# A change to a kernel

A Trainium2 kernel in Tile. Each change is traced through the code before it is run; then its result is given, and at the end why.

## The inputs

From the reference program:

~~~python
D_MODEL = 1024
BATCH = 1
SEQ = 1024
DEPTH = 1
GRID_W = 64
MEM_LEN = 256
BRANCH_W = D_MODEL // 2
N_BRANCH = 3
DN_HEADS = 4
DN_HEAD_DIM = BRANCH_W // DN_HEADS
DN_CHUNK = 64
CONV_W = 5
CONV_PAD = CONV_W // 2
ATT_HEADS = 8
ATT_KV_HEADS = 2
ATT_GROUP = ATT_HEADS // ATT_KV_HEADS
ATT_HEAD_DIM = BRANCH_W // ATT_HEADS
ROPE_AXIS_DIM = ATT_HEAD_DIM // 2
ROPE_PAIRS = ROPE_AXIS_DIM // 2
ROPE_THETA = 10000.0
Q_BLOCK = 128
X_HEADS = 4
X_HEAD_DIM = BRANCH_W // X_HEADS
D_FF = 4 * D_MODEL
EPS = 1e-6
DN_QKV_COLS = 3 * BRANCH_W
DN_Z_COLS = BRANCH_W
DN_BETA_COLS = 2 * DN_HEADS
DN_ALPHA_COLS = 2 * DN_HEADS
ATT_Q_COLS = ATT_HEADS * ATT_HEAD_DIM
ATT_KV_COLS = ATT_KV_HEADS * ATT_HEAD_DIM
X_Q_COLS = X_HEADS * X_HEAD_DIM
GATE_COLS = N_BRANCH * D_MODEL
IN_SPLITS = (DN_QKV_COLS, DN_Z_COLS, DN_BETA_COLS, DN_ALPHA_COLS, ATT_Q_COLS, ATT_KV_COLS, ATT_KV_COLS, X_Q_COLS, GATE_COLS)
IN_COLS = sum(IN_SPLITS)
_drawn_inputs = setup_inputs
def setup_inputs(seed: int = 0) -> dict:
    key = jax.random.key(seed)
    ks = jax.random.split(key, 20)
    f32 = jnp.float32
    def normal(k, shape, scale):
        return jax.random.normal(k, shape, f32) * scale
    def gain(k, shape):
        return 1.0 + 0.02 * jax.random.normal(k, shape, f32)
    x = normal(ks[0], (BATCH, SEQ, D_MODEL), 1.0)
    mem = normal(ks[1], (BATCH, MEM_LEN, D_MODEL), 1.0)
    mix_norm_w = gain(ks[2], (DEPTH, D_MODEL))
    w_in = normal(ks[3], (DEPTH, D_MODEL, IN_COLS), D_MODEL ** -0.5)
    dn_conv_w = normal(ks[4], (DEPTH, CONV_W, DN_QKV_COLS), CONV_W ** -0.5)
    dn_a_log = jnp.log(jax.random.uniform(ks[5], (DEPTH, 2, DN_HEADS), f32, 1.0, 16.0))
    dt = jnp.exp(jax.random.uniform(ks[6], (DEPTH, 2, DN_HEADS), f32, math.log(1e-3), math.log(1e-1)))
    dn_dt_bias = dt + jnp.log(-jnp.expm1(-dt))
    dn_norm_w = gain(ks[7], (DEPTH, DN_HEAD_DIM))
    q_norm_w = gain(ks[8], (DEPTH, ATT_HEAD_DIM))
    k_norm_w = gain(ks[9], (DEPTH, ATT_HEAD_DIM))
    mem_norm_w = gain(ks[10], (DEPTH, D_MODEL))
    w_mem_kv = normal(ks[11], (DEPTH, D_MODEL, 2 * X_HEADS * X_HEAD_DIM), D_MODEL ** -0.5)
    w_branch = normal(ks[12], (DEPTH, N_BRANCH, BRANCH_W, D_MODEL), BRANCH_W ** -0.5)
    w_out = normal(ks[13], (DEPTH, D_MODEL, D_MODEL), D_MODEL ** -0.5)
    ffn_norm_w = gain(ks[14], (DEPTH, D_MODEL))
    w_up = normal(ks[15], (DEPTH, D_MODEL, D_FF), D_MODEL ** -0.5)
    w_down = normal(ks[16], (DEPTH, D_FF, D_MODEL), D_FF ** -0.5)
    final_norm_w = gain(ks[17], (D_MODEL,))
    return {"x": x, "mem": mem, "mix_norm_w": mix_norm_w, "w_in": w_in, "dn_conv_w": dn_conv_w,
            "dn_a_log": dn_a_log, "dn_dt_bias": dn_dt_bias, "dn_norm_w": dn_norm_w,
            "q_norm_w": q_norm_w, "k_norm_w": k_norm_w, "mem_norm_w": mem_norm_w, "w_mem_kv": w_mem_kv,
            "w_branch": w_branch, "w_out": w_out, "ffn_norm_w": ffn_norm_w, "w_up": w_up,
            "w_down": w_down, "final_norm_w": final_norm_w}
def setup_inputs(seed=0):
    import zlib
    import numpy as np
    out = dict(_drawn_inputs(seed))
    spreads = {}
    factors = {'mix_norm_w': 4.882,
     'dn_norm_w': 8.0,
     'q_norm_w': 8.0,
     'k_norm_w': 8.0,
     'mem_norm_w': 8.0,
     'ffn_norm_w': 3.286,
     'final_norm_w': 2.863}
    for name, (base, spread) in spreads.items():
        noise = np.random.default_rng([zlib.crc32(name.encode()), seed]).standard_normal(out[name].shape)
        drawn = base * np.exp(spread * noise) if base else spread * noise
        out[name] = __import__('jax').numpy.asarray(drawn.astype(out[name].dtype))
    for name, factor in factors.items():
        out[name] = (out[name] * factor).astype(out[name].dtype)
    return out
~~~

## The kernel

This version passes the check below. Parts that the changes do not touch are left out, as marked.

~~~python
from contextlib import ExitStack
from itertools import chain
import numpy as np
import concourse.bass as bass
import concourse.tile as tile
from concourse import mybir
F32 = mybir.dt.float32
F32R = mybir.dt.float32r
AF = mybir.ActivationFunctionType
ALU = mybir.AluOpType
AX = mybir.AxisListType
PSUM = bass.MemoryType.PSUM
DRAM = bass.MemoryType.DRAM
D = 1024
S = 1024
P = 128
EPS = 1e-6
# ... lines 18 to 24 stand in the diff
CB_N = 7 * 128
def constants():
    r = np.arange(128)
    half, i = r // 64, r % 64
    ca = np.zeros((128, CA_N), np.float32)
    ca[:, CA_ID:CA_ID + 128] = np.eye(128)
    ca[r, CA_ID64 + i] = 1.0
    c = np.arange(64)
    cb = np.zeros((7, 128, 128), np.float32)
    for y in range(2):
        bwd = ((half + y) % 2)[:, None]
        keep = np.where(bwd == 1, c[None, :] <= i[:, None], c[None, :] >= i[:, None])
        ca[:, CA_MA + y * 64:CA_MA + (y + 1) * 64] = np.where(keep, 0.0, NEG)
        ca[:, CA_SG + y] = np.where(bwd[:, 0] == 1, 1.0, -1.0)
        same = half[:, None] == half[None, :]
        tri = np.where(bwd == 1, i[:, None] >= i[None, :], i[:, None] <= i[None, :]) & same
        cb[y] = tri
        cb[2 + y] = np.concatenate([tri[:, 64:], tri[:, :64]], axis=1)
    ca[:, CA_MX:CA_MX + 64] = np.where(c[None, :] <= i[:, None], 0.0, NEG)
    cb[4] = half[:, None] == half[None, :]
    cb[5] = (half == 0)[:, None]
    cb[6] = (half == 1)[:, None]
    m = np.arange(8)
    chunk = np.where(half[:, None] == 0, m[None, :], 15 - m[None, :])
    pos = np.stack([chunk, np.broadcast_to(i[:, None], (128, 8))], axis=2).astype(np.float32)
    inv = (np.float32(10000.0) ** (-np.arange(16, dtype=np.float32) / np.float32(16))).astype(np.float32)
# ... lines 51 to 55 left out
def bc(ap, axis, n):
    a = ap.unsqueeze(axis)
    shape = list(a.shape)
    shape[axis] = n
    return a.broadcast_to(shape)
class TensorE:
    def __init__(self, tc):
        self.tc, self.pin = tc, False
    def _put(self, ins):
        return self.tc.keep_in_program_order(ins) if self.pin else ins
    def matmul(self, *a, **k):
        return self._put(self.tc.nc.tensor.matmul(*a, **k))
    def transpose(self, *a, **k):
        return self._put(self.tc.nc.tensor.transpose(*a, **k))
def hybrid_block(tc, x, mem, mix_norm_w, w_in, dn_conv_w, dn_a_log, dn_dt_bias, dn_norm_w, q_norm_w, k_norm_w,
                 mem_norm_w, w_mem_kv, w_branch, w_out, ffn_norm_w, w_up, w_down, final_norm_w, ca_d, cb_d, rope_d,
                 out, dbg=None):
    nc = tc.nc
    pe, act, dve, gp = TensorE(tc), nc.scalar, nc.vector, nc.gpsimd
    def ld(out, in_):
        if out.dtype == F32R:
            out = out.bitcast(F32)
        if in_.dtype == F32R:
            in_ = in_.bitcast(F32)
        return nc.sync.dma_start(out=out, in_=in_)
    dbg = dbg or {}
    top = ExitStack()
    def pool(st, name, bufs=1, space=None, side=None):
# ... lines 84 to 91 left out
    dram = pool(top, "dram", space=DRAM)
    con = pool(top, "con")
    cor = pool(top, "cor", side="right")
    sml = pool(top, "sml", bufs=4)
    wst = pool(top, "wst", bufs=2)
    gp.memset(con.tile([P, 24], F32, name="pad_l"), 0.0)
    gp.memset(cor.tile([P, 8], F32, name="pad_r"), 0.0)
    ca = con.tile([P, CA_N], F32, name="ca")
    ident = ca[:, CA_ID:CA_ID + 128]
# ... lines 101 to 105 left out
    gp.memset(mhalf, -0.5)
    def rsq(o, i, scale, bias, eng=None):
        n = list(i.shape)
        t = sml.tile([P, 64], F32, name="rsq_t", tag="rsq_t")
# ... lines 110 to 112 left out
        (eng or dve).tensor_scalar(out=tv, in0=i, scalar1=float(scale), scalar2=float(bias), op0=ALU.mult, op1=ALU.add)
        gp.tensor_tensor(out=o, in0=tv, in1=mv, op=ALU.pow)
    def split(hi, lo, src, eng=None):
        act.copy(out=hi, in_=src)
        (eng or dve).tensor_tensor(out=lo, in0=src, in1=hi.bitcast(F32), op=ALU.subtract)
    early, wlo = [False], [None]
    def wunit(src, kt, cols, at=None):
        at = at or (lambda n: wst.tile([P, kt, cols], F32R, name=n, tag=n))
        raw = wst.tile([P, kt, cols], F32, name="w_raw", tag="w_raw")
        hi, lo = at("w_hi"), at("w_lo")
        with tc.high_priority() if early[0] else ExitStack():
            ld(out=raw, in_=src.rearrange("(k p) c -> p k c", p=P))
            split(hi, lo, raw, wlo[0])
        return hi, lo
    def gemm_steps(ps, pairs):
        n = len(pairs)
        for i, (lh, ll, rh, rl) in enumerate(pairs):
            pe.matmul(ps, lhsT=lh, rhs=rh, start=i == 0, stop=False)
            yield
            pe.matmul(ps, lhsT=lh, rhs=rl, start=False, stop=False)
            yield
            pe.matmul(ps, lhsT=ll, rhs=rh, start=False, stop=i == n - 1)
            yield
    def gemm(ps, pairs):
        for _ in gemm_steps(ps, pairs):
            pass
    def ld_rows(t, ap, m, c=slice(None), store=False):
        for h, j in enumerate((m, 15 - m)):
            a, b = t[h * 64:(h + 1) * 64, c], ap[j * 64:(j + 1) * 64, c]
            ld(out=b if store else a, in_=a if store else b)
    def dump(name, src):
        if name in dbg:
            ld(out=dbg[name], in_=src)
    g_d = [[dram.tile([P, S], F32, name=f"g_d{b}_{m}") for m in range(8)] for b in range(3)]
    mk_d = dram.tile([2, P, 4, 256], F32, name="mk_d")
    mv_d = dram.tile([2, P, 4, 2, P], F32, name="mv_d")
    qT_d = dram.tile([8, P, 4, P], F32, name="qT_d")
    kT_d = dram.tile([8, P, 4, P], F32, name="kT_d")
    kn_d = dram.tile([8, P, 4, P], F32, name="kn_d")
    vn_d = dram.tile([8, P, 4, P], F32, name="vn_d")
    z_d = dram.tile([8, P, 4, P], F32, name="z_d")
    at_d = [dram.tile([P, 8, 64], F32, name=f"at_d{m}") for m in range(8)]
    xs_d = dram.tile([8, 2, 8, 64, 64], F32, name="xs_d")
    ts_d = dram.tile([8, 2, 8, 64, 64], F32, name="ts_d")
    bt_d = dram.tile([2, 8, 4, 2, 64], F32, name="bt_d")
    qs_d = dram.tile([8, P, S], F32, name="qs_d")
    ka_d = dram.tile([P, 2, S], F32, name="ka_d")
    kb_d = dram.tile([P, 2, S], F32, name="kb_d")
    vz_d = dram.tile([P, 8, 2, 64], F32, name="vz_d")
# ... lines 162 to 167 stand in the diff
    def ps_mm():
        return pmm.tile([P, 512], F32, name="ps_mm", tag="mm")
    def ps_dn():
        return pp.tile([P, 512], F32, name="ps_dn", tag="dn", bufs=4)
    def ps_t(dt=F32):
        return pp.tile([P, 512], dt, name="ps_t", tag="tt")
    hst = ExitStack()
    hp = pool(hst, "hp")
    ev = pool(hst, "ev", bufs=4)
    hTh = [hp.tile([P, 8, 512], F32R, name=f"hTh{i}") for i in range(2)]
    hTl = [hp.tile([P, 8, 512], F32R, name=f"hTl{i}") for i in range(2)]
    def norm_rs(xt, name, junkp):
        jk = junkp.tile([P, D], F32, name="jk", tag="jk", bufs=1)
        ss = sml.tile([P, 1], F32, name="ss", tag="ss")
        rs = sml.tile([P, 1], F32, name="rs", tag="rs")
        act.activation(out=jk, in_=xt, func=AF.Square, accum_out=ss)
        rsq(rs, ss, 1.0 / D, EPS)
        return rs
    beta = cor.tile([P, 2, 8, 4], F32, name="beta")
    nbeta = cor.tile([P, 2, 8, 4], F32, name="nbeta")
    gc = cor.tile([P, 2, 8, 4], F32, name="gc")
    eg = cor.tile([P, 2, 8, 4], F32, name="eg")
    egs = cor.tile([P, 2, 8, 4], F32, name="egs")
    kd = cor.tile([P, 2, 8, 4], F32, name="kd")
    el = [(cor, con)[i].tile([P, 2, 8, 4], F32, name=f"el{i}") for i in range(2)]
    epsq = cor.tile([P, 8, 4], F32, name="epsq")
# ... lines 194 to 201 left out
    xts = [p0.tile([P, D], F32, name="xt", tag="xt", bufs=8) for _ in range(8)]
    wbc = p0.tile([P, D], F32, name="wbc", bufs=1)
    wrow = p0.tile([1, D], F32, name="wrow", bufs=1)
    one1 = p0.tile([1, P], F32, name="one1", bufs=1)
    gp.memset(one1, 1.0)
    ld_rows(xts[0], x, 0)
    ld(out=wrow, in_=mix_norm_w)
    ld(out=ca, in_=ca_d)
    for i in range(1, 4):
        ld_rows(xts[i], x, i)
    for c in range(0, D, 512):
        ps = ps_mm()
        pe.matmul(ps, lhsT=one1, rhs=wrow[:, c:c + 512], start=True, stop=True)
        act.copy(out=wbc[:, c:c + 512], in_=ps)
    act.copy(out=identr, in_=ident)
    first[4] = wunit(w_in[:, 4 * P:5 * P], 8, P)
    for i in range(4, 6):
        ld_rows(xts[i], x, i)
    first[0] = wunit(w_in[:, 0:P], 8, P)
    for i in range(6, 8):
        ld_rows(xts[i], x, i)
    for m in range(8):
# ... lines 224 to 226 left out
        for g in range(2):
            ps = ps_dn()
            for j in range(4):
                pe.transpose(ps[:, j * P:(j + 1) * P], xt[:, (4 * g + j) * P:(4 * g + j + 1) * P], ident)
            o = (slice(None), slice(4 * g, 4 * g + 4), slice((m % 4) * P, (m % 4 + 1) * P))
            split(hTh[m // 4][o], hTl[m // 4][o], ps.rearrange("p (k t) -> p k t", k=4))
    st.close()
    braw = wst.tile([P, 8, 64], F32, name="w_raw", tag="w_raw")
    bhl = gpl.tile([P, 8, 128], F32R, name="b_hl", bufs=1)
    ld(out=braw, in_=w_in[:, C_BA:C_BA + 64].rearrange("(k p) c -> p k c", p=P))
    split(bhl[:, :, 0:64], bhl[:, :, 64:128], braw)
    def proj_tok(ps, wh, wl, m):
        f, t = m // 4, slice((m % 4) * P, (m % 4 + 1) * P)
        gemm(ps, [(hTh[f][:, k, t], hTl[f][:, k, t], wh[:, k], wl[:, k]) for k in range(8)])
    def proj_ch(ps, wh, wl, f):
        gemm(ps, [(wh[:, k], wl[:, k], hTh[f][:, k], hTl[f][:, k]) for k in range(8)])
    R = [slice(0, 64), slice(64, 128)]
    head = {}
    for ct in (4, 0):
        head[ct] = ps_mm()
# ... lines 247 to 250 left out
    def decay():
        ba = gpl.tile([P, 8, 16], F32, name="ba", bufs=1)
        baT = gpl.tile([P, S], F32, name="baT", bufs=1)
        for f in range(2):
# ... lines 255 to 258 left out
            act.copy(out=baT[:, f * 512:(f + 1) * 512], in_=ps)
        ps = ps_dn()
        for m in range(8):
            pe.matmul(ps[:, m * 16:(m + 1) * 16], lhsT=baT[:, m * P:(m + 1) * P], rhs=id64[:, 0:16], start=True, stop=True)
        act.copy(out=ba, in_=ps[:, 0:128].rearrange("p (m c) -> p m c", m=8))
        cb = gpl.tile([P, 7, P], F32, name="cb")
        ld(out=cb, in_=cb_d)
        al = gpl.tile([P, 2, 4], F32, name="al")
        dt = gpl.tile([P, 2, 4], F32, name="dt")
        for h in range(2):
            for y in range(2):
                d = (h + y) % 2
                ld(out=al[h * 64:(h + 1) * 64, y], in_=dn_a_log[d:d + 1].broadcast_to([64, 4]))
                ld(out=dt[h * 64:(h + 1) * 64, y], in_=dn_dt_bias[d:d + 1].broadcast_to([64, 4]))
        bt = gpl.tile([P, 2, 8, 4], F32, name="bt")
        sp = gpl.tile([P, 2, 8, 4], F32, name="sp")
        for h in range(2):
            r = slice(h * 64, (h + 1) * 64)
            for y in range(2):
                d = (h + y) % 2
                dve.tensor_copy(out=bt[r, y], in_=ba[r, :, d * 4:d * 4 + 4])
                dve.tensor_tensor(out=sp[r, y], in0=ba[r, :, 8 + d * 4:8 + d * 4 + 4], in1=bc(dt[r, y], 1, 8), op=ALU.add)
        dve.tensor_scalar(out=bt, in0=bt, scalar1=-80.0, scalar2=None, op0=ALU.max)
        act.activation(out=bt, in_=bt, func=AF.Exp, scale=-1.0)
        dve.tensor_scalar(out=bt, in0=bt, scalar1=1.0, scalar2=None, op0=ALU.add)
# ... lines 284 to 291 left out
        dve.tensor_scalar(out=w, in0=e, scalar1=2.0, scalar2=None, op0=ALU.add)
# ... lines 293 to 296 left out
        for n in (13, 11, 9, 7, 5, 3):
            dve.scalar_tensor_tensor(out=q, in0=q, scalar=1.0 / n, in1=w, op0=ALU.add, op1=ALU.mult)
        dve.scalar_tensor_tensor(out=q, in0=q, scalar=1.0, in1=z, op0=ALU.add, op1=ALU.mult)
        dve.tensor_scalar(out=sp, in0=sp, scalar1=0.0, scalar2=None, op0=ALU.max)
        dve.scalar_tensor_tensor(out=sp, in0=q, scalar=2.0, in1=sp, op0=ALU.mult, op1=ALU.add)
        act.activation(out=al, in_=al, func=AF.Exp)
        dve.tensor_scalar(out=al, in0=al, scalar1=-1.0, scalar2=None, op0=ALU.mult)
        for y in range(2):
            dve.tensor_tensor(out=sp[:, y], in0=sp[:, y], in1=bc(al[:, y], 1, 8), op=ALU.mult)
# ... lines 306 to 313 left out
        pe.transpose(psg[:64, 320:448], beta.rearrange("p y m h -> p (y m h)"), ident)
        def fl(t):
            return t.rearrange("p y m h -> p (y m h)")
        act.copy(out=fl(gc), in_=psg[:, 0:64])
        split(gch, gcl, gc, gp)
        act.activation(out=fl(eg), in_=psg[:, 0:64], func=AF.Exp)
        act.activation(out=fl(egs), in_=psg[:, 64:128], func=AF.Exp)
        dve.tensor_tensor(out=fl(kd), in0=psg[:, 128:192], in1=fl(gc), op=ALU.subtract)
# ... lines 322 to 325 left out
        act.copy(out=btt, in_=psg[:64, 320:448])
        ld(out=bt_d.rearrange("y m h f c -> (y m h) (f c)"), in_=btt)
# ... lines 328 to 334 left out
        ld(out=cw[:, :, j], in_=dn_conv_w[j:j + 1].rearrange("o (t p) -> p (o t)", p=P))
    ones = cor.tile([P, 2], F32, name="ones")
    gp.memset(ones, 1.0)
    def conv_tile(ct):
        wh, wl = first.pop(ct, None) or wunit(w_in[:, ct * P:(ct + 1) * P], 8, P)
        xn = cv.tile([P, S], F32, name="c_x", tag="c_x")
        acc = cv.tile([P, S], F32, name="c_acc", tag="c_acc")
        th = cv.tile([P, S], F32, name="c_th", tag="c_th", bufs=1)
        for f in range(2):
            ps = head.pop(ct, None) if f == 0 else None
            if ps is None:
                ps = ps_mm()
                proj_ch(ps, wh, wl, f)
            pv = ps.rearrange("p (m h c) -> p m h c", h=2, c=64)
            act.copy(out=xn[:, f * 256:f * 256 + 256].rearrange("p (m c) -> p m c", c=64), in_=pv[:, :, 0])
            act.copy(out=xn[:, 768 - f * 256:1024 - f * 256].rearrange("p (m c) -> p m c", c=64), in_=pv[:, ::-1, 1])
        act.activation(out=acc, in_=xn, func=AF.Copy, scale=cw[:, ct, 2:3])
        for j in (0, 1, 3, 4):
            s = j - 2
            o = slice(max(0, -s), S - max(0, s))
            i = slice(max(0, s), S + min(0, s))
            dve.scalar_tensor_tensor(out=acc[:, o], in0=xn[:, i], scalar=cw[:, ct, j:j + 1], in1=acc[:, o],
                                     op0=ALU.mult, op1=ALU.add)
# ... lines 358 to 363 left out
        dve.scalar_tensor_tensor(out=ov[:, :, 0], in0=t0, scalar=1.0, in1=a0, op0=ALU.add, op1=ALU.mult)
        dve.scalar_tensor_tensor(out=ov[:, :, 1], in0=t1, scalar=1.0, in1=a1, op0=ALU.add, op1=ALU.mult)
# ... lines 366 to 370 left out
    def to_token(src):
        dst = cv.tile([P, S], F32, name="c_tok", tag="c_tok")
        for g in range(2):
            ps = ps_t()
            for j in range(4):
                pe.transpose(ps[:, j * P:(j + 1) * P], src[:, (4 * g + j) * P:(4 * g + j + 1) * P], ident)
            act.copy(out=dst[:, g * 512:(g + 1) * 512], in_=ps)
        return dst
    for h in range(4):
# ... lines 380 to 382 left out
        jk = cv.tile([P, S], F32, name="c_jk", tag="c_th", bufs=1)
        ss = sml.tile([P, 8], F32, name="k_ss", tag="k_ss")
        rk = sml.tile([P, 8], F32, name="k_rk", tag="k_rk")
        act.activation(out=jk, in_=kt, func=AF.Square)
        dve.tensor_reduce(out=ss, in_=tiles(jk), axis=AX.X, op=ALU.add)
        rsq(rk, ss, 1.0, 4 * EPS)
        dve.tensor_tensor(out=tiles(kt), in0=tiles(kt), in1=bc(rk, 2, P), op=ALU.mult)
        ld(out=dram_tiles(kn_d, h), in_=tiles(kt))
        kk = to_token(kt)
        ld(out=dram_tiles(kT_d, h), in_=tiles(kk))
# ... lines 393 to 395 left out
        ld(out=dram_tiles(qT_d, h), in_=tiles(q2))
        sq = cv.tile([P, S], F32, name="c_sq", tag="c_th", bufs=1)
        act.activation(out=sq, in_=q2, func=AF.Square)
# ... lines 399 to 403 left out
        dve.tensor_scalar(out=epsq[:, :, h], in0=psq[:, 0:16].rearrange("p (m o) -> p m o", o=2)[:, :, 0],
                          scalar1=4 * EPS, scalar2=EPS * 16 * 128, op0=ALU.add, op1=ALU.mult)
    def prep(m):
        kq = pr.tile([P, 2, 4, P], F32, name="kq", tag="kq")
        ld(out=kq[:, 0], in_=kT_d[m])
        ld(out=kq[:, 1], in_=qT_d[m])
        ps = ps_dn()
        for h in range(4):
            for s in range(2):
                for f in range(2):
                    r = slice(f * 64, (f + 1) * 64)
# ... lines 415 to 417 left out
        for j, part in enumerate((gch, gcl)):
            rb = pr.tile([P, 2, 4, 64], F32R, name="rb", tag=f"rb{j}", bufs=1)
            gp.tensor_tensor(out=rb, in0=bc(bc(id64, 1, 4), 1, 2), in1=bc(part[:, :, m].bitcast(F32), 3, 64), op=ALU.mult)
            pe.matmul(psb, lhsT=onb, rhs=rb.rearrange("p y h c -> p (y h c)"), start=j == 0, stop=j == 1)
        df = pr.tile([P, 2, 4, 64], F32, name="df", tag="df")
        dd = pr.tile([P, 2, 2, 4, 64], F32, name="dd", tag="dd")
        dve.tensor_tensor(out=df, in0=psb.rearrange("p (y h c) -> p y h c", y=2, h=4), in1=bc(gc[:, :, m], 3, 64),
                          op=ALU.subtract)
# ... lines 426 to 433 left out
        ld(out=at_d[m].rearrange("p (y h) c -> p y h c", y=2), in_=dd[:, 0])
        dve.tensor_tensor(out=dd[:, 1], in0=bc(kk, 1, 2), in1=dd[:, 1], op=ALU.mult)
        dve.tensor_tensor(out=dd[:, 1], in0=dd[:, 1], in1=bc(nbeta[:, :, m], 3, 64), op=ALU.mult)
        for f in range(2):
            r = slice(f * 64, (f + 1) * 64)
# ... lines 439 to 441 left out
    def gate_z():
        for h in range(4):
            wh, wl = wunit(w_in[:, C_Z + h * P:C_Z + (h + 1) * P], 8, P)
            for f in range(2):
                ps = ps_mm()
# ... lines 447 to 449 left out
                dve.scalar_tensor_tensor(out=th, in0=th, scalar=1.0, in1=ps, op0=ALU.add, op1=ALU.mult)
# ... lines 451 to 460 left out
        ld(out=dram_tiles(vn_d, h), in_=tiles(vt))
        next(zs)
    ld(out=wdn, in_=dn_norm_w.rearrange("o d -> d o"))
    ld(out=X, in_=xs_d.rearrange("m f a r c -> (m f a) r c"))
# ... lines 465 to 467 left out
    for _ in zs:
# ... lines 469 to 474 left out
    def wtok(c0):
        hi = tkp.tile([P, 8, 256], F32R, name="t_hi", tag="t_hi", bufs=1)
        lo = tkp.tile([P, 8, 256], F32R, name="t_lo", tag="t_lo", bufs=1)
        for k in range(0, 8, 4):
            raw = wst.tile([P, 4, 256], F32, name="w_raw", tag="w_raw")
            ld(out=raw, in_=w_in[k * P:(k + 4) * P, c0:c0 + 256].rearrange("(k p) c -> p k c", p=P))
            split(hi[:, k:k + 4], lo[:, k:k + 4], raw, wlo[0])
# ... lines 482 to 486 left out
    mwb = xp.tile([P, D], F32, name="mwb", bufs=1)
    ld(out=mwb, in_=mem_norm_w.broadcast_to([P, D]))
    mts = []
    for m in range(2):
        xt = xp.tile([P, D], F32, name="mt", tag="mt", bufs=2)
        ld(out=xt, in_=mem[m * P:(m + 1) * P])
        ss = sml.tile([P, 2], F32, name="mss", tag="cnm")
        rs = sml.tile([P, 1], F32, name="rs", tag="rs")
        for f in range(2):
            act.activation(out=xp.tile([P, 512], F32, name="m_jk", tag="m_jk"), in_=xt[:, f * 512:(f + 1) * 512], func=AF.Square, accum_out=ss[:, f:f + 1])
        gp.tensor_tensor(out=rs, in0=ss[:, 0:1], in1=ss[:, 1:2], op=ALU.add)
        rsq(rs, rs, 1.0 / D, EPS, gp)
        dve.scalar_tensor_tensor(out=xt, in0=xt, scalar=rs, in1=mwb, op0=ALU.mult, op1=ALU.mult)
        mts.append(xt)
    def mem_norm():
        for m, xt in enumerate(mts):
            for g in range(2):
                ps = ps_dn()
                for j in range(4):
                    pe.transpose(ps[:, j * P:(j + 1) * P], xt[:, (4 * g + j) * P:(4 * g + j + 1) * P], ident)
                o = (slice(None), slice(4 * g, 4 * g + 4), slice(m * P, (m + 1) * P))
                split(mTh[o], mTl[o], ps.rearrange("p (k t) -> p k t", k=4))
            yield
    rope = tkp.tile([P, 2, 8, 64], F32, name="rope", bufs=1)
    ld(out=rope, in_=rope_d.rearrange("p s (m c) -> p s m c", m=8))
    ropeq = tkp.tile([P, 2, 8, 64], F32, name="ropeq", bufs=1)
    qkw = tkp.tile([P, 2, 64], F32, name="qkw", bufs=1)
    ld(out=qkw[:, 0], in_=q_norm_w.broadcast_to([P, 64]))
    ld(out=qkw[:, 1], in_=k_norm_w.broadcast_to([P, 64]))
    gp.tensor_tensor(out=ropeq, in0=rope, in1=bc(bc(qkw[:, 0], 1, 8), 1, 2), op=ALU.mult)
    gp.tensor_tensor(out=rope, in0=rope, in1=bc(bc(qkw[:, 1], 1, 8), 1, 2), op=ALU.mult)
    def rope_norm(hi, lo, src, nh, tab, m, sc, bi):
# ... lines 519 to 524 left out
        for h in range(nh):
            jk = tkp.tile([P, 64], F32, name="r_jk", tag="r_jk")
# ... lines 527 to 536 left out
        act.copy(out=hi, in_=x0)
# ... lines 538 to 541 left out
    turns = []
# ... lines 543 to 612 left out
    for i, _ in enumerate(chain(keys(), queries())):
# ... lines 614 to 616 left out
    for _ in other:
# ... lines 618 to 636 left out
        for _ in range(n):
            next(gt, None)
    for j in range(1, 63):
# ... lines 640 to 642 left out
        dve.tensor_tensor(out=X[:, j + 1:, 0:j], in0=X[:, j + 1:, 0:j], in1=t, op=ALU.add)
    gp.memset(X.rearrange("p r c -> p (r c)")[:, 0::65], 1.0)
    dve.tensor_tensor(out=X, in0=X, in1=bc(bcol, 1, 64), op=ALU.mult)
    ld(out=ts_d.rearrange("m f a r c -> (m f a) r c"), in_=X)
# ... lines 647 to 652 left out
    kA = kvp.tile([P, 2, S], F32R, name="kA", bufs=1)
    kB = kvp.tile([P, 2, S], F32R, name="kB", bufs=1)
# ... lines 655 to 661 left out
    for t in Tr + Ar:
        gp.memset(t, 0.0)
# ... lines 664 to 669 left out
    def scan_pre(n):
# ... lines 671 to 675 left out
        ys = slice(y * 4, y * 4 + 4)
        tf = dp.tile([P, 4, 64], F32, name="tf", tag="tf")
        ld(out=tf[R[a]], in_=ts_d[m, a, ys].rearrange("h r c -> r h c"))
        ld(out=tr[R[b], :, R[b]], in_=ts_d[m, b, ys].rearrange("h r c -> r h c"))
# ... lines 680 to 682 left out
        ld(out=kn, in_=kn_d[m])
        ld(out=vn, in_=vn_d[m])
        ld(out=wq[:, :, 1:3], in_=qT_d[m].rearrange("p h (f c) -> p h f c", f=2))
        for f in range(2):
            ld(out=ar[R[f], :, R[1 - f]], in_=at_d[m][R[f], ys])
        ps = nps2()
        for h in range(4):
            pe.matmul(ps[R[a], h * 64:(h + 1) * 64], lhsT=tf[R[a], h], rhs=ident[R[a], R[a]], start=True, stop=True)
        act.copy(out=tr[R[a], :, R[a]], in_=ps[R[a], :256].rearrange("p (h c) -> p h c", h=4))
        ke = dp.tile([P, 4, P], F32, name="ke", tag="ke")
        gp.tensor_tensor(out=ke, in0=kn, in1=bc(kd[:, y, m], 2, P), op=ALU.mult)
        u = dp.tile([P, 4, P], F32, name="u", tag="u")
        ps = nps2()
        for h in range(4):
            pe.matmul(ps[:, h * P:(h + 1) * P], lhsT=tr[:, h], rhs=vn[:, h], start=True, stop=True)
        act.copy(out=f4(u), in_=ps)
        if n > 0:
            gp.tensor_tensor(out=kn, in0=kn, in1=bc(eg[:, y, m], 2, P), op=ALU.mult)
# ... lines 701 to 703 left out
            act.copy(out=wq[:, :, 0::3], in_=ps.rearrange("p (h f c) -> p h f c", h=4, f=2))
        return y, m, [y, 1 - y], ar, ke, u, wq
    def scan_main(n, pre):
# ... lines 707 to 709 left out
        if n > 0:
            for f in range(2):
                ps = nps()
                pss.append(ps)
# ... lines 714 to 716 left out
                dve.tensor_tensor(out=f4(u)[R[f]], in0=f4(u)[R[f]], in1=ps[R[f]], op=ALU.subtract)
# ... lines 718 to 722 left out
        for f in range(2 if n < 15 else 0):
            s, ps = St[pair[f]], psk[f]
            if n == 0:
                act.copy(out=f4(s), in_=ps)
            else:
                for h in range(4):
                    dve.scalar_tensor_tensor(out=s[:, h], in0=s[:, h], scalar=el[f][:, y, m, h:h + 1],
                                             in1=ps[:, h * P:(h + 1) * P], op0=ALU.mult, op1=ALU.add)
        for f, ps in enumerate(pss):
# ... lines 732 to 734 left out
        ps = nps()
        for h in range(4):
            scan_end[0] = pe.matmul(ps[:, h * P:(h + 1) * P], lhsT=ar[:, h], rhs=u[:, h], start=True, stop=True)
        if n == 0:
            act.copy(out=f4(oacc[m]), in_=ps)
        elif y == 0:
            dve.tensor_tensor(out=f4(oacc[m]), in0=f4(o), in1=ps, op=ALU.add)
        else:
            dve.tensor_tensor(out=f4(o), in0=f4(o), in1=ps, op=ALU.add)
            gp.tensor_tensor(out=oacc[m], in0=oacc[m], in1=o, op=ALU.add)
    def dn_out(m):
        o = oacc[m]
        jk = dp.tile([P, 4, P], F32, name="o_jk", tag="vn")
        ss = sml.tile([P, 4], F32, name="o_ss", tag="o_ss")
        rs = sml.tile([P, 4], F32, name="o_rs", tag="o_rs")
        act.activation(out=jk, in_=o, func=AF.Square)
        dve.tensor_reduce(out=ss, in_=jk, axis=AX.X, op=ALU.add)
        dve.scalar_tensor_tensor(out=ss, in0=ss, scalar=4.0 / 128, in1=epsq[:, m], op0=ALU.mult, op1=ALU.add)
        gp.tensor_tensor(out=rs, in0=ss, in1=mhalf[:, :4], op=ALU.pow)
# ... lines 754 to 756 left out
        ld(out=zt, in_=z_d[m])
        ps = nps2()
        for h in range(4):
            pe.transpose(ps[:, h * P:(h + 1) * P], o[:, h], ident)
        pv = ps.rearrange("p (h f c) -> p h f c", h=4, f=2)
        yv = yt.rearrange("p h (f c) -> p h f c", f=2)
        zv = zt.rearrange("p h (f c) -> p h f c", f=2)
        for f in range(2):
            dve.scalar_tensor_tensor(out=yv[:, :, f], in0=pv[:, :, 1 - f], scalar=wdn, in1=zv[:, :, f],
                                     op0=ALU.mult, op1=ALU.mult)
        ld(out=y_d[0].rearrange("k p t -> p k t")[:, :, m * P:(m + 1) * P], in_=yt)
# ... lines 768 to 789 left out
    ld(out=vr, in_=vz_d)
    vv = vr.rearrange("p m g d -> p g m d")
    act.copy(out=vz[:, :, :, 0:64], in_=vv)
    dve.tensor_tensor(out=vz[:, :, :, 64:128], in0=vv, in1=vz[:, :, :, 0:64].bitcast(F32), op=ALU.subtract)
    def softmax_rows(ps, p_out, rinv, nmx, sm):
        dve.tensor_reduce(out=nmx, in_=ps, axis=AX.X, op=ALU.max, negate=True)
        act.activation(out=p_out, in_=ps, func=AF.Exp, bias=nmx, accum_out=sm)
# ... lines 797 to 799 left out
    def q_scores(t):
# ... lines 801 to 806 left out
        ps = pp.tile([P, S], F32, name="ps_s", tag="ss")
        lq = tq["qh"][:, j2, qi * P:(qi + 1) * P]
        for f in range(2):
            c = slice(f * 512, (f + 1) * 512)
            pe.matmul(ps[:, c], lhsT=lq, rhs=kB[:, g, c], start=True, stop=False)
            pe.matmul(ps[:, c], lhsT=lq, rhs=kA[:, g, c], start=False, stop=True)
        pm = ap.tile([P, S], F32, name="pm", tag="pm", bufs=3)
        nmx = sml.tile([P, 1], F32, name="nmx", tag="nmx")
        sm = sml.tile([P, 1], F32, name="sm", tag="sm")
        rv = sml.tile([P, 1], F32, name="rv", tag="rv")
# ... lines 817 to 822 left out
    def q_trans(t, kg):
        i, qi = t // 2, t % 2
        if qi == 0 and kg == 0:
# ... lines 826 to 828 left out
        for j in range(4):
            pe.transpose(pt[:, j * P:(j + 1) * P], tq[t][:, (4 * kg + j) * P:(4 * kg + j + 1) * P], ident)
        o = (slice(None), slice(4 * kg, 4 * kg + 4), slice(qi * P, (qi + 1) * P))
        split(pth[i][o], ptl[i][o], pt.rearrange("p (k t) -> p k t", k=4))
    def q_out(i):
# ... lines 834 to 843 left out
        act.copy(out=ys[a:a + 64], in_=po[b:b + 64])
        dve.tensor_tensor(out=yt[a:a + 64], in0=po[a:a + 64], in1=ys[a:a + 64], op=ALU.add)
# ... lines 846 to 848 left out
    def cross():
        for h in range(4):
# ... lines 851 to 856 left out
            for f in range(2):
# ... lines 858 to 862 left out
                def scores(qp):
                    ps = ps_mm()
                    for qi in range(2):
                        c = slice((2 * qp + qi) * P, (2 * qp + qi + 1) * P)
                        gemm(ps[:, qi * 256:(qi + 1) * 256], [(xhl[:, 0, c], xhl[:, 1, c], mkv[:, 0], mkv[:, 1])])
                    pm = xp.tile([P, 2, 256], F32, name="cpm", tag="cpm", bufs=2)
                    nmx = sml.tile([P, 2], F32, name="cnm", tag="cnm")
                    sm = sml.tile([P, 2], F32, name="csm", tag="csm")
                    pv = ps.rearrange("p (q k) -> p q k", q=2)
                    dve.tensor_reduce(out=nmx, in_=pv, axis=AX.X, op=ALU.max, negate=True)
                    dve.tensor_scalar(out=nmx, in0=nmx, scalar1=XS, scalar2=None, op0=ALU.mult)
                    for qi in range(2):
                        act.activation(out=pm[:, qi], in_=pv[:, qi], func=AF.Exp, bias=nmx[:, qi:qi + 1], scale=XS,
                                       accum_out=sm[:, qi:qi + 1])
                    dve.reciprocal(out=sm, in_=sm)
                    dve.tensor_tensor(out=pm, in0=pm, in1=bc(sm, 2, 256), op=ALU.mult)
                    pms.append(pm)
                def turned(qp):
                    pt = ps_t()
                    for k in range(2):
                        for qi in range(2):
                            pe.transpose(pt[:, (2 * k + qi) * P:(2 * k + qi + 1) * P], pms[qp][:, qi, k * P:(k + 1) * P],
                                         ident)
                    o = (slice(None), slice(None), slice(qp * 256, (qp + 1) * 256))
                    split(cph[o], cpl[o], pt.rearrange("p (k t) -> p k t", k=2))
# ... lines 888 to 892 left out
                turned(0)
                yield
                yield
                turned(1)
                yield
                po = ps_mm()
                gemm(po, [(mvh[:, k], mvl[:, k], cph[:, k], cpl[:, k]) for k in range(2)])
                yt = xp.tile([P, 512], F32, name="cyt", tag="cyt")
                act.copy(out=yt, in_=po)
# ... lines 902 to 908 left out
    pe.pin = True
# ... lines 910 to 925 left out
    for _ in cr:
        pass
    pe.pin = False
    ast.close()
    kst.close()
    sc = pool(top, "sc", bufs=2, side="right")
    U1 = pool(top, "U1", bufs=22, side="right")
    for _ in gt:
# ... lines 934 to 938 left out
    pq = pool(top, "pq", bufs=6, space=PSUM)
    def ps2():
        return pq.tile([P, 512], F32, name="ps2", tag="ps2")
    U2 = pool(top, "U2", bufs=18)
    def ut(name, dt=F32, shape=(P, D), two=False):
        return (U2 if two else U1).tile(list(shape), dt, name=name, tag="u2" if two else "u1")
    acc = [None] * 8
    mgh = [[None] * 4 for _ in range(2)]
    mgl = [[None] * 4 for _ in range(2)]
    order = (0, 2, 1)
    for bi, b in enumerate(order):
        yh, yl = [], []
        for k in range(4):
            raw = sc.tile([P, S], F32, name="y_raw", tag="jk", bufs=1) if bi else sc.tile([P, S], F32, name="y_raw", tag="g_l")
            ld(out=raw, in_=y_d[b][k])
            yh.append(ut("g_yh", F32R, two=bi == 1))
            yl.append(ut("g_yl", F32R, two=bi == 1))
            split(yh[k], yl[k], raw)
        for mt in range(8):
            if bi == 0:
                acc[mt] = ut("g_acc")
            tt = sc.tile([P, S], F32, name="g_l", tag="g_l")
            ld(out=tt, in_=g_d[b][mt])
            if mt % 2 == 0:
                bh, bl = wunit(w_branch[b][:, mt * P:(mt + 2) * P], 4, 256)
            mo = slice((mt % 2) * P, (mt % 2 + 1) * P)
            if bi == 2 and mt % 2 == 0:
                for f in range(2):
                    mgh[f][mt // 2] = ut("mgh", F32R, (P, 2, 512), True)
                    mgl[f][mt // 2] = ut("mgl", F32R, (P, 2, 512), True)
            for f in range(2):
                c = slice(f * 512, (f + 1) * 512)
                py = ps2() if bi == 2 else ps_mm()
                gemm(py, [(bh[:, k, mo], bl[:, k, mo], yh[k][:, c], yl[k][:, c]) for k in range(4)])
                t = tt[:, c]
                if bi == 0:
                    dve.scalar_tensor_tensor(out=acc[mt][:, c], in0=t, scalar=1.0, in1=py, op0=ALU.add, op1=ALU.mult)
                else:
                    dve.scalar_tensor_tensor(out=t, in0=t, scalar=1.0, in1=py, op0=ALU.add, op1=ALU.mult)
                    (dve if bi == 2 and mt > 5 else gp).tensor_tensor(out=acc[mt][:, c], in0=acc[mt][:, c], in1=t, op=ALU.add)
                if bi == 2:
                    split(mgh[f][mt // 2][:, mt % 2], mgl[f][mt // 2][:, mt % 2], acc[mt][:, c])
    woh, wol = [], []
    for k in range(8):
        raw = wst.tile([P, 8, P], F32, name="w_raw", tag="w_raw").rearrange("p k c -> p (k c)")
        ld(out=raw, in_=w_out[k * P:(k + 1) * P])
        woh.append(ut("woh", F32R, two=k < 1))
        wol.append(ut("wol", F32R, two=k < 1))
# ... lines 987 to 1002 stand in the diff
        t = slice((m % 4) * P, (m % 4 + 1) * P)
        x2 = ut("x2")
        xs.append(x2)
        ld_rows(x2, x, m)
        for f in range(2):
            c = slice(f * 512, (f + 1) * 512)
            ps = ps2()
            gemm(ps, [(mgh[f2][k // 2][:, k % 2, t], mgl[f2][k // 2][:, k % 2, t], woh[k][:, c], wol[k][:, c])
                      for k in range(8)])
            dve.scalar_tensor_tensor(out=x2[:, c], in0=ps, scalar=0.5, in1=x2[:, c], op0=ALU.mult, op1=ALU.add)
# ... lines 1013 to 1042 stand in the diff
        rsq(rs, rs, 1.0 / D, EPS)
        return rs
    def store(q, m, c):
        for h, j in enumerate((m, 15 - m)):
            q.dma_start(out=out[j * 64:(j + 1) * 64, c], in_=o[m][h * 64:(h + 1) * 64, c])
    def finish(m):
        act.activation(out=o[m][:, 0:512], in_=o[m][:, 0:512], func=AF.Copy, scale=rs3[m])
        if m > 5:
            store(act, m, slice(0, 512))
        dve.scalar_tensor_tensor(out=o[m][:, 512:1024], in0=o[m][:, 512:1024], scalar=rs3[m], in1=lwb[:, 512:1024],
                                 op0=ALU.mult, op1=ALU.mult)
        if m > 5:
# ... lines 1055 to 1109 stand in the diff
_INS = ["x", "mem", "mix_norm_w", "w_in", "dn_conv_w", "dn_a_log", "dn_dt_bias", "dn_norm_w", "q_norm_w", "k_norm_w",
        "mem_norm_w", "w_mem_kv", "w_branch", "w_out", "ffn_norm_w", "w_up", "w_down", "final_norm_w"]
_SQUEEZE = {"x", "mem", "w_in", "dn_conv_w", "dn_a_log", "dn_dt_bias", "w_mem_kv", "w_branch", "w_out", "w_up", "w_down"}
def kernel(**inputs):
    import concourse.bacc as bacc
    from concourse.bass_utils import run_bass_kernel_spmd
    nc = bacc.Bacc("TRN2", target_bir_lowering=False, num_devices=1)
    arrays, args = {}, []
    def add(name, a):
        arrays[name] = a
        args.append(nc.dram_tensor(name, a.shape, mybir.dt.from_np(a.dtype), kind="ExternalInput").ap())
    for name in _INS:
        a = np.ascontiguousarray(inputs[name])
        add(f"in_{name}_dram", a[0] if name in _SQUEEZE else a)
    for name, a in zip(("ca", "cb", "rope"), constants()):
        add(f"in_{name}_dram", a)
    out = nc.dram_tensor("out_0_dram", (S, D), F32, kind="ExternalOutput").ap()
    with tile.TileContext(nc, schedule_with_timeline_sim=True) as tc:
        hybrid_block(tc, *args, out)
    r = run_bass_kernel_spmd(nc, [arrays], core_ids=[0])
    return r.results[0]["out_0_dram"].reshape(1, S, D)
~~~

## The check

Each version is built for the chip and then run in the instruction-level simulator with its race detector on. The run must end, and the outputs must be finite and agree with the reference within bounds. A version can fail by a data race, a semaphore race, a deadlock, NaN or inf, wrong values, a read of memory that it has not written, or a refusal by the build. The simulator fills memory that was never written with NaN and refuses most reads of bytes that still belong to an earlier tile. Tile gives a tile its slot at its first write; tiles of one tag take their slots in the order in which the code first writes them, while other ready work may be reordered; a deadlock over slots is found when the kernel is built. The race detector takes semaphore waits and drains, with what follows from them, as order. Queue order serves between TensorE's matmuls and transposes, except in the row-tile case below; on another engine it does not order a compute instruction's write after an earlier compute instruction's read, whatever the distance. It also counts as data races, when nothing orders them, two engines on one PSUM bank and 32-partition quadrant, reads included; two matmuls from different row tiles of one tiling mode into one bank and quadrant; and two Pool instructions in which different Q7 cores both read or both write the same 16 partitions, the cores being counted from each operand's start partition. Most reads of SBUF or PSUM bytes last written under another tensor's name are refused, padding included.

## Change 1, to the kernel above

~~~diff
--- before.py
+++ after.py
@@ -18,7 +18,7 @@
 NEG = -300.0
 GATES = (7, 3)
 FILL = (3, 4, 5)
-FB = 2
+KG = 4
 LEAD = (12, 12)
 C_QKV, C_Z, C_BA, C_AQ, C_AKV, C_XQ, C_G = 0, 1536, 2048, 2064, 2576, 2832, 3344
 CA_ID, CA_ID64, CA_MA, CA_MX, CA_SG, CA_N = 0, 128, 192, 320, 384, 386
@@ -162,6 +162,7 @@
     xq_d = dram.tile([4, 2, P, S], F32, name="xq_d")
     y_d = [dram.tile([4, P, S], F32, name=f"y_d{i}") for i in range(3)]
     x2_d = [dram.tile([P, D], F32, name=f"x2_d{m}") for m in range(8)]
+    a_d = [dram.tile([P, S], F32, name=f"a_d{i}") for i in range(32)]
     ph1 = ExitStack()
     pmm = pool(top, "pmm", bufs=2, space=PSUM)
     pp = pool(ph1, "pp", bufs=2, space=PSUM)
@@ -987,16 +988,16 @@
         split(woh[k], wol[k], raw)
     fwb = sc.tile([P, D], F32, name="fwb", tag="g_l")
     ld(out=fwb, in_=ffn_norm_w.broadcast_to([P, D]))
-    hfh = [[None] * 4 for _ in range(2)]
-    hfl = [[None] * 4 for _ in range(2)]
-    def transposed(m, g):
-        t = slice((m % 4) * P, (m % 4 + 1) * P)
+    hs = {}
+    def turned(name, src, m):
+        if name not in hs:
+            hs[name] = [[ut("hs", F32R, (P, 2, 512), two=name in ("B11", "B21", "T3", "T2")) for i in range(2)] for _ in range(2)]
         ps = ps_mm()
         for j in range(4):
-            pe.transpose(ps[:, j * P:(j + 1) * P], xs[m][:, (4 * g + j) * P:(4 * g + j + 1) * P], ident)
+            pe.transpose(ps[:, j * P:(j + 1) * P], src[:, j * P:(j + 1) * P], ident)
         pv = ps.rearrange("p (k t) -> p k t", k=4)
         for q in range(2):
-            split(hfh[m // 4][2 * g + q][:, :, t], hfl[m // 4][2 * g + q][:, :, t], pv[:, 2 * q:2 * q + 2])
+            split(hs[name][0][q][:, :, m * P:(m + 1) * P], hs[name][1][q][:, :, m * P:(m + 1) * P], pv[:, 2 * q:2 * q + 2])
     xs = []
     for m in range(8):
         f2 = m // 4
@@ -1013,30 +1014,111 @@
         ld(out=x2_d[m], in_=x2)
         rs = norm_rs(x2, f"f{m}", sc)
         dve.scalar_tensor_tensor(out=x2, in0=x2, scalar=rs, in1=fwb, op0=ALU.mult, op1=ALU.mult)
-        if m % 4 == 3:
-            for k in range(4):
-                hfh[f2][k] = ut("hfh", F32R, (P, 2, 512), True)
-                hfl[f2][k] = ut("hfl", F32R, (P, 2, 512), True)
         if m >= 4:
-            transposed(m - 4, 0)
-            transposed(m - 4, 1)
+            turned("B11", xs[m - 4][:, 0:512], m - 4)
+            turned("B21", xs[m - 4][:, 512:1024], m - 4)
+    turns = []
+    for m in range(4):
+        e = gp if m < 2 else dve
+        b11, b21, b12, b22 = xs[m][:, 0:512], xs[m][:, 512:1024], xs[m + 4][:, 0:512], xs[m + 4][:, 512:1024]
+        t3 = sc.tile([P, 512], F32, name="t3", tag="g_t")
+        e.tensor_tensor(out=t3, in0=b22, in1=b12, op=ALU.subtract)
+        e.tensor_tensor(out=b12, in0=b12, in1=b11, op=ALU.subtract)
+        e.tensor_tensor(out=b11, in0=t3, in1=b11, op=ALU.add)
+        e.tensor_tensor(out=b21, in0=b21, in1=b11, op=ALU.subtract)
+        turns += [("T3", t3, m), ("T2", b11, m), ("T1", b12, m), ("B22", b22, m), ("T4", b21, m)]
     o, ss3, rs3 = [None] * 8, {}, {}
-    def up(w, f, ah, al_, between=()):
-        c = slice(f * 512, (f + 1) * 512)
-        ps = ps2()
-        pairs = [(w[0][:, k], w[1][:, k], hfh[f][k // 2][:, k % 2], hfl[f][k // 2][:, k % 2]) for k in range(8)]
-        for i, _ in enumerate(gemm_steps(ps, pairs)):
-            if i % 6 == 5 and between:
-                transposed(*between.pop(0))
-        r = sc.tile([P, 512], F32, name="f_r", tag="g_t")
-        act.activation(out=r, in_=ps, func=AF.Relu)
-        dve.tensor_tensor(out=r, in0=r, in1=r, op=ALU.mult)
-        split(ah[:, c], al_[:, c], r)
-    def down(m, c, a, wd):
-        t = slice(m * P, (m + 1) * P)
-        ps = ps2()[:, :c.stop - c.start]
-        gemm(ps, [(a[k][0][:, t], a[k][1][:, t], wd[k][0][:, c], wd[k][1][:, c]) for k in range(FB)])
-        dve.tensor_tensor(out=o[m][:, c], in0=o[m][:, c], in1=ps, op=ALU.add)
+    def w_raw(t):
+        raw = wst.tile([P, 8, P], F32, name="w_raw", tag="w_raw")
+        ld(out=raw, in_=w_up[:, t * P:(t + 1) * P].rearrange("(k p) c -> p k c", p=P))
+        return raw
+    def halves(src, two=False):
+        w = ut("ws", F32R, (P, 2, 4, P), two=two)
+        split(w[:, 0], w[:, 1], src)
+        return w
+    def weights(u, ws):
+        r0, r1 = w_raw(2 * u), w_raw(2 * u + 1)
+        s12 = wst.tile([P, 2, 4, P], F32, name="w_s12", tag="w_hi")
+        s34 = wst.tile([P, 2, 4, P], F32, name="w_s34", tag="w_lo")
+        a11, a12, a21, a22 = r0[:, 0:4], r0[:, 4:8], r1[:, 0:4], r1[:, 4:8]
+        s1, s2, s3, s4 = s12[:, 0], s12[:, 1], s34[:, 0], s34[:, 1]
+        if not ws:
+            ws["P1"] = halves(a11)
+        gp.tensor_tensor(out=s1, in0=a21, in1=a22, op=ALU.add)
+        gp.tensor_tensor(out=s2, in0=s1, in1=a11, op=ALU.subtract)
+        gp.tensor_tensor(out=s3, in0=a11, in1=a21, op=ALU.subtract)
+        gp.tensor_tensor(out=s4, in0=a12, in1=s2, op=ALU.subtract)
+        for name, src in (("P6", s2), ("P2", a12), ("P7", s3), ("P4", a22), ("P5", s1), ("P3", s4)):
+            if name not in ws:
+                ws[name] = halves(src)
+        return ws
+    RHS = {"P1": "B11", "P2": "B21", "P3": "B22", "P4": "T4", "P5": "T1", "P6": "T2", "P7": "T3"}
+    def product(ws, name, between=(), every=4):
+        ps, w, (bh, bl) = ps2(), ws[name], hs[RHS[name]]
+        i = 0
+        for k in range(4):
+            for lw, rb in ((w[:, 0, k], bh), (w[:, 0, k], bl), (w[:, 1, k], bh)):
+                pe.matmul(ps, lhsT=lw, rhs=rb[k // 2][:, k % 2], start=i == 0, stop=i == 11)
+                i += 1
+                if i % every == 0 and between:
+                    turned(*between.pop(0))
+        return ps
+    def add(out, a, b):
+        dve.tensor_tensor(out=out, in0=a, in1=b, op=ALU.add)
+    def square(t):
+        dve.scalar_tensor_tensor(out=t, in0=t, scalar=0.0, in1=t, op0=ALU.max, op1=ALU.mult)
+    class Unit:
+        def __init__(self, u, lead=False, tag="g_l"):
+            self.u, self.ws, self.r0 = u, {}, None
+            if lead:
+                raw = w_raw(2 * u)
+                self.ws = {"P1": halves(raw[:, 0:4], True), "P2": halves(raw[:, 4:8])}
+            else:
+                weights(u, self.ws)
+            self.t = sc.tile([P, 512], F32, name="f_t", tag=tag, **({"bufs": 1} if tag == "jk" else {}))
+        def p1(self, *a):
+            act.copy(out=self.t, in_=product(self.ws, "P1", *a))
+        def p2(self, *a):
+            ps = product(self.ws, "P2", *a)
+            self.r0 = self.r0 or ut("f_a", F32, (P, 2, 512), two=True)
+            add(self.r0[:, 0], self.t, ps)
+            square(self.r0[:, 0])
+        def p6(self):
+            ps = product(self.ws, "P6")
+            self.r0 = self.r0 or ut("f_a", F32, (P, 2, 512), two=True)
+            add(self.r0[:, 1], self.t, ps)
+        def rest(self):
+            r0, r1 = self.r0, ut("f_a", F32, (P, 2, 512), two=True)
+            add(r1[:, 1], r0[:, 1], product(self.ws, "P7"))
+            add(r1[:, 0], r1[:, 1], product(self.ws, "P4"))
+            square(r1[:, 0])
+            ps = product(self.ws, "P5")
+            add(r0[:, 1], r0[:, 1], ps)
+            add(r1[:, 1], r1[:, 1], ps)
+            square(r1[:, 1])
+            ld(out=a_d[2 * self.u + 1], in_=r1.rearrange("p f t -> p (f t)"))
+            add(r0[:, 1], r0[:, 1], product(self.ws, "P3"))
+            square(r0[:, 1])
+            ld(out=a_d[2 * self.u], in_=r0.rearrange("p f t -> p (f t)"))
+    pe.pin = True
+    lead = [Unit(0, True, "jk"), Unit(1, True)]
+    lead[0].p1(turns)
+    lead[1].p1(turns, 3)
+    lead[0].p2(turns, 2)
+    lead[1].p2(turns, 2)
+    for t in turns:
+        turned(*t)
+    pe.pin = False
+    for un in lead:
+        weights(un.u, un.ws)
+        un.p6()
+        un.rest()
+    for u in range(2, 16):
+        un = Unit(u)
+        un.p1()
+        un.p6()
+        un.p2()
+        un.rest()
     def factor(m, j):
         rs = sml.tile([P, 1], F32, name="rs", tag="rs")
         dve.tensor_reduce(out=rs, in_=ss3[m][:, :j], axis=AX.X, op=ALU.add)
@@ -1055,55 +1137,49 @@
             store(nc.sync, m, slice(512, 1024))
         else:
             ld_rows(o[m], out, m, store=True)
-    lwb = None
-    for blk in range(32 // FB):
-        a, wu = [], []
-        for ft in range(FB):
-            wu.append(wunit(w_up[:, (blk * FB + ft) * P:(blk * FB + ft + 1) * P], 8, P))
-            a.append((ut("ah", F32R), ut("al", F32R)))
-            if blk > 0 or ft > 1:
-                up(wu[ft], 0, *a[ft])
-                up(wu[ft], 1, *a[ft])
-            elif ft == 1:
-                pe.pin = True
-                turns = [(m, g) for m in range(4, 8) for g in range(2)]
-                up(wu[0], 0, *a[0], turns)
-                up(wu[1], 0, *a[1], turns)
-                pe.pin = False
-                up(wu[0], 1, *a[0])
-                up(wu[1], 1, *a[1])
-        wd = []
-        for k in range(FB):
-            raw = wst.tile([P, 8, P], F32, name="w_raw", tag="w_raw").rearrange("p k c -> p (k c)")
-            r = (blk * FB + k) * P
-            ld(out=raw, in_=w_down[r:r + P])
-            two = blk % 2 == 1 and k == FB - 1
-            wd.append((ut("wdh", F32R, two=two), ut("wdl", F32R, two=two)))
-            split(*wd[k], raw, gp)
-        if blk == 0:
+    lwb = sc.tile([P, D], F32, name="lwb", tag="g_l")
+    ld(out=lwb, in_=final_norm_w.unsqueeze(0).broadcast_to([P, D]))
+    ssa = sml.tile([P, 8, 4], F32, name="ss3", bufs=1)
+    for m in range(8):
+        o[m] = ut("o")
+        ld(out=o[m], in_=x2_d[m])
+        ss3[m] = ssa[:, m]
+    for half in range(2):
+        c0 = half * 512
+        ps = [ps2() if m < 6 else ps_mm() for m in range(8)]
+        for kg in range(32 // KG):
+            a, wd = [], []
+            for k in range(kg * KG, (kg + 1) * KG):
+                raw = wst.tile([P, 8, P], F32, name="w_raw", tag="w_raw").rearrange("p k c -> p (k c)")
+                ld(out=raw, in_=a_d[k])
+                a.append((ut("ah", F32R, two=k % 2 == 0), ut("al", F32R, two=k % 2 == 0)))
+                split(*a[-1], raw)
+                raw = sc.tile([P, 512], F32, name="d_raw", tag="g_t")
+                ld(out=raw, in_=w_down[k * P:(k + 1) * P, c0:c0 + 512])
+                wd.append(ut("wd", F32R, (P, 2, 512), two=k % 2 == 1))
+                split(wd[-1][:, 0], wd[-1][:, 1], raw, gp)
+            last = kg == 32 // KG - 1
             for m in range(8):
-                o[m] = ut("o")
-                ld(out=o[m], in_=x2_d[m])
-        if blk == 32 // FB - 1:
-            lwb = sc.tile([P, D], F32, name="lwb", tag="g_l")
-            ld(out=lwb, in_=final_norm_w.unsqueeze(0).broadcast_to([P, D]))
-        for m in range(8):
-            last = blk == 32 // FB - 1
-            cs = (slice(0, 512), slice(512, 1024)) if not (last and m == 7) else (slice(0, 512), slice(512, 768), slice(768, 1024))
-            if last:
-                ss3[m] = sml.tile([P, 4], F32, name="ss3", tag="ss3", bufs=4)
-            for j, c in enumerate(cs):
-                down(m, c, a, wd)
-                if last:
-                    act.activation(out=sc.tile([P, 512], F32, name="jk3", tag="g_t")[:, :c.stop - c.start], in_=o[m][:, c],
-                                   func=AF.Square, accum_out=ss3[m][:, j:j + 1])
-                    if j == 0:
-                        gp.tensor_tensor(out=o[m][:, c], in0=o[m][:, c], in1=lwb[:, c], op=ALU.mult)
-            if last and m < 6:
-                rs3[m] = factor(m, len(cs))
-                finish(m)
+                t = slice(m * P, (m + 1) * P)
+                cs = (slice(0, 256), slice(256, 512)) if last and half and m == 7 else (slice(0, 512),)
+                for j, c in enumerate(cs):
+                    for i, ((ah, al), w) in enumerate(zip(a, wd)):
+                        pe.matmul(ps[m][:, c], lhsT=ah[:, t], rhs=w[:, 0, c], start=kg == 0 and i == 0, stop=False)
+                        pe.matmul(ps[m][:, c], lhsT=ah[:, t], rhs=w[:, 1, c], start=False, stop=False)
+                        pe.matmul(ps[m][:, c], lhsT=al[:, t], rhs=w[:, 0, c], start=False, stop=last and i == KG - 1)
+                    if not last:
+                        continue
+                    oc = slice(c0 + c.start, c0 + c.stop)
+                    dve.tensor_tensor(out=o[m][:, oc], in0=o[m][:, oc], in1=ps[m][:, c], op=ALU.add)
+                    act.activation(out=sc.tile([P, D], F32, name="jk3", tag="jk", bufs=1)[:, :c.stop - c.start], in_=o[m][:, oc],
+                                   func=AF.Square, accum_out=ss3[m][:, half + j:half + j + 1])
+                    if half == 0:
+                        gp.tensor_tensor(out=o[m][:, oc], in0=o[m][:, oc], in1=lwb[:, oc], op=ALU.mult)
+                if last and half and m < 6:
+                    rs3[m] = factor(m, 2)
+                    finish(m)
     for m in (6, 7):
-        rs3[m] = factor(m, len(cs) - 7 + m)
+        rs3[m] = factor(m, m - 4)
     finish(7)
     finish(6)
     top.close()
~~~

### Trace

1. Hunks in order.
   - Constants: `FB = 2` becomes `KG = 4`.
   - DRAM: 32 `a_d` tiles of [128, 1024] fp32.
   - `transposed` becomes `turned(name, src, m)`. It creates four [P, 2, 512] F32R tiles per name, in U2 for B11, B21, T3 and T2, and in U1 for T1, B22 and T4. It uses `ps_mm` banks.
   - Output projection loop: the `hfh`/`hfl` creation goes, and `turned` on B11 and B21 runs from m = 4.
   - Four in-place passes over `xs`, with `t3` in `sc` tag `g_t`.
   - `up`/`down` become `w_raw`, `halves`, `weights`, `product` and `Unit`, using `wst` tags `w_raw`, `w_hi` and `w_lo`, `ws` tiles in U1/U2, `f_a` tiles in U2 and `f_t` in `sc`.
   - Two leads run first, then units 2 to 15.
   - The down projection is rebuilt over 8 PSUM banks, per half of the columns, with `a_d` read back.

2. Algebra. With A as weight tiles and B as transposed activations, the code forms s1 = a21+a22, s2 = s1-a11, s3 = a11-a21 and s4 = a12-s2. On the other side it forms t3 = b22-b12, T1 = b12-b11 (in b12), T2 = t3+b11 = b22-b12+b11 (in b11), and b21-T2 (in b21).
   - `rest` gives r1[:,1] = P1+P6+P7, then r1[:,0] adds P4, whose right side is b21-T2. That is C21 with the proper sign.
   - r0[:,1] = P1+P6+P5+P3 is C12, and r1[:,1] plus P5 is C22.
   - `square` computes max(t,0)*t, the squared relu.
   The values are right on paper.

3. Are the B11 and B21 sources overwritten too early? `turned("B11", xs[m - 4]...)` stands in the m loop, before the in-place ops in program order, and Tile orders the later write after the read. Closed.

4. Operand legality. `add(self.r0[:, 0], self.t, ps)` takes one PSUM input on VectorE, within the limit of one that the Trainium skill's PSUM page gives. The `gp.tensor_tensor` lines of `weights` touch only `wst` tiles in SBUF. `product` writes 512 fp32, one bank. Nothing here is illegal.

5. The two-slot `g_t` tag with four `t3` tiles: can t3 of m = 2 get a slot? It needs t3 of m = 0 released, which follows the first turn, `("T3", t3, 0)`, popped at i = 4 of `lead[0].p1`. That turn needs only the m = 0 ops on GpSimd. t3 of m = 3 needs turn 5, `("T3", t3, 1)`, also independent of m = 2 and 3. No cycle here.

6. U1 count (22 slots). The output projection holds 14 `woh`/`wol` and 8 `x2`, which is 22. After it the 14 are free. The lead P2 tiles take 2 (`halves(raw[:, 4:8])` with `two=False`), giving 10. T1, B22 and T4 take 12, giving 22. This fits exactly. When the turns end the 8 `xs` slots return, so the leads' `weights` can draw on 8 slots plus whatever P2 has freed. Per unit that is P6, P7, P4, P5 and P3, five tiles. Closed.

7. U2 count up to the leads (`U2 = pool(top, "U2", bufs=18)`). `mgh`/`mgl` take 16 and `woh[0]`/`wol[0]` take 2, which is 18. At m = 4 the f = 0 set of eight is finished, since `f2 = m // 4` is now 1. B11 and B21 take those eight: 8 + 2 + 8 = 18. After m = 7 the other eight `mg` tiles and the two `wo` tiles are released, leaving 8.

8. U2 through the leads. `self.ws = {"P1": halves(raw[:, 0:4], True), ...}` takes one slot for each of two leads: 10. Turn 0 creates T3 (4): 14. Turn 1 creates T2 (4): 18. The pool is full, but legally so far.
   - `lead[0].p1` ends the life of its P1 tile and `lead[1].p1` ends the other. `weights` does not remake P1, because `if not ws` is false for a lead. That leaves 16.
   - `lead[0].p2` writes `self.r0 = self.r0 or ut("f_a", F32, (P, 2, 512), two=True)`: 17.
   - `lead[1].p2` writes its own r0: 18.

9. Could any of the 16 `hs` tiles be released at this point? `RHS` maps P1 to B11, P2 to B21, P6 to T2 and P7 to T3. The loop `for u in range(2, 16)` calls `un.p1()`, `un.p6()`, `un.p2()` and `un.rest()`, so all sixteen are read up to unit 15. A tile's release depends on all its accessors. None is free before then.

10. The third `f_a`. The loop `for un in lead` starts with lead 0: `weights`, `p6` (r0 already exists), then `rest`, whose first line is `r0, r1 = self.r0, ut("f_a", F32, (P, 2, 512), two=True)` and whose first write is `add(r1[:, 1], r0[:, 1], product(self.ws, "P7"))`. It needs a nineteenth slot. Who can give it one?
   - r0 of lead 0: its last reader is `ld(out=a_d[2 * self.u], in_=r0...)`, at the end of the same `rest`. It follows `square(r0[:, 1])`, which follows the P3 add. Before that, r0[:,1] must be read by the r1 write itself, so this release waits on the blocked instruction.
   - r0 of lead 1: it is read and stored in `lead[1].rest`, which also needs its own r1. That r1's first write comes after lead 0's r1 in the same tag. First writes keep code order, so it cannot overtake, and it would need a slot in any case.
   - `hs` tiles: held until unit 15, whose own `f_a` first writes come later in the tag.
   Each candidate waits on the blocked write, directly or through tag order. The cycle is closed.

11. Could reordering save it? Postponing lead 1's r0 until after lead 0's r1 would break the code order of first writes: r0 of lead 1 is written in `lead[1].p2(turns, 2)`, before any `rest`. The two P1 slots were already counted as returned. Could r0 and r1 share a slot or lie in U1? `ut(... two=True)` selects U2 with tag `u2`, and each [P, 2, 512] fp32 tile fills a slot. No escape.

12. Contrast with units 2 to 15: r0 and r1 are the only `f_a` tiles of a unit, 16 + 2 = 18, which fits with the previous unit's pair being recycled. Only the two overlapping leads exceed the pool.

13. Remaining places, briefly.
   - Down projection: `ps2()` six times plus `ps_mm()` twice is eight banks.
   - `ss3` columns: half 0 writes column 0 and half 1 writes column 1, with column 2 as well for m = 7. `factor(m, m - 4)` reads 2 columns for m = 6 and 3 for m = 7. All are written first.
   - `a_d` reads follow the stores through DRAM tiles that Tile tracks.

14. Weighing. The algebra, operand rules and U1 count hold. The U2 count fails by one slot on every schedule: 16 persistent right-hand tiles, two lead r0 tiles, and an r1 that must be written before either r0 can be released. A slot cycle of this kind is found when the kernel is built, ahead of any simulated value. The forecast is a deadlock over the `u2` slots at the first write of lead 0's r1.

Verdict before the run: it deadlocks (chance of passing: 4 in 100).

### Result

The version deadlocked.

~~~text
DeadlockException: Deadlock detected!
Tile d_raw_14547 (needed by I-14548, InstDMACopy from kernel.py::80) is waiting for a slot of tag 'g_t' of pool 'sc' (bufs=2); all of that tag's slots are held by d_raw_14525, d_raw_14536.
Tile f_a_12381 (needed by I-12395, InstTensorTensor from kernel.py::1067) is waiting for a slot of tag 'u2' of pool 'U2' (bufs=18); all of that tag's slots are held by f_a_12260, f_a_12330, hs_11772, hs_11773, hs_11774, hs_11775, hs_11785, hs_11786, hs_11787, hs_11788, hs_12087, hs_12088, hs_12089, hs_12090, hs_12104, hs_12105, hs_12106, hs_12107.
Tile w_raw_12824 (needed by I-12825, InstDMACopy from kernel.py::80) is waiting for a slot of tag 'w_raw' (without tag= or offset=, a tile's tag is its name) of pool 'wst' (bufs=2); all of that tag's slots are held by w_raw_12685, w_raw_12687.
Tile ps2_12513 (needed by I-12514, InstMatmult from kernel.py::67) is waiting for a slot of tag 'ps2' (without tag= or offset=, a tile's tag is its name) of pool 'pq' (bufs=6); all of that tag's slots are held by ps2_12382, ps2_12396, ps2_12411, ps2_12428, ps2_12484, ps2_12498.
Tile ws_12698 (needed by I-12699, InstTensorCopy from kernel.py::116) is waiting for a slot of tag 'u1' of pool 'U1' (bufs=22); all of that tag's slots are held by hs_12121, hs_12122, hs_12123, hs_12124, hs_12139, hs_12140, hs_12141, hs_12142, hs_12155, hs_12156, hs_12157, hs_12158, ws_12463, ws_12466, ws_12552, ws_12559, ws_12562, ws_12565, ws_12568, ws_12571, ws_12574, ws_12691.
If the tiles on a line above must be live at the same time, raise bufs= for their tag or give some of them another tag.
  line 1203, in kernel: with tile.TileContext(nc, schedule_with_timeline_sim=True) as tc:
~~~

## Why change 1 failed

Another version passed the same check. Against the failing version (the hunks that bear on the fault; 2 others are left out):

~~~diff
--- before.py
+++ after.py
@@ -1069,7 +1069,7 @@
         dve.scalar_tensor_tensor(out=t, in0=t, scalar=0.0, in1=t, op0=ALU.max, op1=ALU.mult)
     class Unit:
         def __init__(self, u, lead=False, tag="g_l"):
-            self.u, self.ws, self.r0 = u, {}, None
+            self.u, self.ws, self.r0, self.lead = u, {}, None, lead
             if lead:
                 raw = w_raw(2 * u)
                 self.ws = {"P1": halves(raw[:, 0:4], True), "P2": halves(raw[:, 4:8])}
@@ -1088,7 +1088,7 @@
             self.r0 = self.r0 or ut("f_a", F32, (P, 2, 512), two=True)
             add(self.r0[:, 1], self.t, ps)
         def rest(self):
-            r0, r1 = self.r0, ut("f_a", F32, (P, 2, 512), two=True)
+            r0, r1 = self.r0, ut("f_a", F32, (P, 2, 512), two=not self.lead)
             add(r1[:, 1], r0[:, 1], product(self.ws, "P7"))
             add(r1[:, 0], r1[:, 1], product(self.ws, "P4"))
             square(r1[:, 0])
~~~

The cycle is over `bufs=18` of U2, tag `u2`. The `RHS` table keeps B11, B21, T2 and T3 live to the last unit, because every unit multiplies by them; each is four tiles, so 16 slots. `lead[0].p2(turns, 2)` and `lead[1].p2(turns, 2)` both run before either `rest`, and each takes an `f_a` for r0: 18.

`rest` of the first lead then asks for r1 with `two=True`. Its first write, `add(r1[:, 1], r0[:, 1], product(self.ws, "P7"))`, is a nineteenth slot. Lead 0's r0 is released only after its store, which comes later in the same `rest`. Lead 1's r0 waits for its own r1, which follows in the same tag. The message names this: f_a_12381, needed by I-12395, waits while f_a_12260, f_a_12330 and 16 `hs` tiles hold U2. The lines for `ps2`, `w_raw`, `u1` and `g_t` are likely work stalled behind it.

The deciding rules are the stated slot rules: a slot at first write, in code order within a tag.

The repair keeps `lead` in the unit and writes `two=not self.lead`, so a lead's r1 goes to U1, where the eight `xs` slots and the two P2 slots come free. That removes the nineteenth claim; it is a cure. Units 2 to 15 keep r1 in U2: 16 + 2 = 18.

On a chip. The build stops while the instructions are being ordered, so no program exists and nothing reaches a chip.

The trace in hindsight. The forecast was right. Step 10 decided it: r1 of the first lead needs a nineteenth U2 slot, and every holder waits on it; step 8 supplied the count. The message lists exactly two `f_a` and 16 `hs` tiles. Recounted: U2 goes 8, 10, 14, 18, 16, 17, 18. U1 goes 8 + 2 + 12 = 22 during the leads. The result settles the doubts of steps 9 to 11: no `hs` tile came free, and reordering found no way out.

To carry over. When two units are interleaved ahead of a loop, count their accumulators together against the pool, with the operands that stay live to the last unit, at the first write of each further tile of that tag.
